# A change to a kernel

A Trainium2 kernel in raw Bass. Each change is traced through the code before it is run; then its result is given, and at the end why.

## The inputs

From the reference program:

~~~python
D_MODEL = 1024
BATCH = 1
SEQ = 256
DEPTH = 2
GRID_W = 64
MEM_LEN = 256
HEAD_DIM = 64
DA_HEADS = 4
DA_VDIM = 2 * HEAD_DIM
DA_QK = DA_HEADS * 2 * HEAD_DIM
DA_V = DA_HEADS * DA_VDIM
Q_BLOCK = 128
NA_HEADS = 8
NA_W = NA_HEADS * HEAD_DIM
NA_WIN_ROWS = 8
NA_WIN_COLS = 16
NA_QCOLS = 16
NA_KCOLS = 32
SC_W = 512
SC_K = 3
N_BRANCH = 3
BRANCH_W = 512
IN_SPLITS = (DA_QK, DA_QK, DA_V, NA_W, NA_W, NA_W, SC_W, SC_W, SC_W, N_BRANCH * D_MODEL)
IN_COLS = 7680
XA_HEADS = 4
XA_DIM = D_MODEL // XA_HEADS
D_FF = 2816
FFN_K = 3
ROPE_THETA = 10000.0
LN_EPS = 1e-5
D_MIX = D_MODEL
GLA_HEADS = 4
GLA_DK = 64
GLA_DV = 128
GLA_QK = GLA_HEADS * GLA_DK
GLA_WIDTH = GLA_HEADS * GLA_DV
GLA_LOWRANK = 16
GLA_TAU = 16.0
GLA_CHUNK = 64
SSD_HEADS = 8
SSD_HEADDIM = 64
SSD_WIDTH = SSD_HEADS * SSD_HEADDIM
SSD_GROUPS = 2
SSD_STATE = 64
SSD_BC = SSD_GROUPS * SSD_STATE
SSD_CONV = 4
SSD_CONV_DIM = SSD_WIDTH + 2 * SSD_BC
SSD_CHUNK = 128
D_FF_2 = 3584
N_EXPERTS = 8
TOP_K = 2
EPS = 1e-6
def setup_inputs(seed=0):
    out = dict(first_inputs(seed))
    for name, value in second_inputs(seed + 1).items():
        if name != "x":
            out[name + "_2"] = value
    return out
def setup_inputs(seed=0):
    import zlib
    import numpy as np
    out = dict(_drawn_inputs(seed))
    spreads = {}
    factors = {'lam_q1': 3.766,
     'lam_q2': 4.191,
     'lam_k2': 5.825,
     'subln_g': 8.0,
     'rpb': 8.0,
     'ffn_conv_b': 7.385,
     'norm1_w_2': 3.745,
     'gla_a_b_2': 5.076,
     'gla_norm_w_2': 8.0,
     'conv_b_2': 6.269,
     'ssd_norm_w_2': 26.762,
     'norm2_w_2': 3.473,
     'final_norm_w_2': 23.072,
     'd_skip_2': 30.057}
    for name, (base, spread) in spreads.items():
        noise = np.random.default_rng([zlib.crc32(name.encode()), seed]).standard_normal(out[name].shape)
        drawn = base * np.exp(spread * noise) if base else spread * noise
        out[name] = __import__('jax').numpy.asarray(drawn.astype(out[name].dtype))
    for name, factor in factors.items():
        out[name] = (out[name] * factor).astype(out[name].dtype)
    return out
~~~

## The kernel

This version passes the check below. Parts that the changes do not touch are left out, as marked.

~~~python
import math
from contextlib import ExitStack, contextmanager
import numpy as np
import concourse.bass as bass
from concourse import mybir
F32 = mybir.dt.float32
F32R = mybir.dt.float32r
ALU = mybir.AluOpType
ACT = mybir.ActivationFunctionType
AX = mybir.AxisListType
P = 128
TOK = 256
D = 1024
KD = D // P
# ... lines 15 to 17 left out
CH = 2048
CW = CH // KD
# ... lines 20 to 22 left out
ETILES = EC // P
# ... lines 24 to 33 left out
    def __init__(self, eng, own, given=()):
        self.eng, self.own, self.last = eng, own, own
        self.here, self.followed = {s.name: 1 for s in given}, set()
    def now(self, sem):
        return self.here.get(sem.name, 0)
    def bump(self, sem, by=1):
        self.followed.add(sem.name)
        self.here[sem.name] = self.here.get(sem.name, 0) + by
    def next(self, sem, by=1):
        self.bump(sem, by)
        return self.now(sem)
    def count(self, sem):
        self.last = sem if sem is not None else self.own
        self.bump(self.last)
        return self.last
# ... lines 49 to 58 left out
C_ID, C_ROT, C_COS, C_SIN, C_TRI, C_BAN, C_DIAG, C_WIN, C_HALF, C_EPS1, C_EPS2, C_ONE, C_IOTA = (
    0, 128, 256, 512, 768, 896, 1024, 1152, 1216, 1218, 1219, 1220, 1221)
C_ALL = C_IOTA + P
A_LNG, A_LNB, A_SUB, A_SCW, A_FF, A_LAM0, A_LAM1, A_LAMV = 0, 24, 48, 49, 61, 149, 150, 151
A_ALL = A_LAMV + 256
B_N1, B_N2, B_ADA, B_AB, B_GN, B_CW, B_CB, B_DTB, B_ALOG, B_DS, B_SN = 0, 8, 16, 64, 66, 67, 91, 97, 105, 113, 117
# ... lines 65 to 95 left out
def program(nc, io):
    w_in, w_branch, w_mix, xa_q, xa_kv, xa_o, ffn_in, ffn_out = (
        io[n] for n in ("w_in", "w_branch", "w_mix_out", "xa_q", "xa_kv", "xa_o", "ffn_w_in", "ffn_w_out"))
    with ExitStack() as ctx:
        def sb(name, *shape, dt=F32):
            return ctx.enter_context(nc.sbuf_tensor(name, [P, *shape], dt))
        def sem(name):
            return ctx.enter_context(nc.semaphore(name))
        def tiles(ap, k):
            return ap.rearrange("p (k t) -> p k t", k=k)
        def spread(ap, k):
            return ap.rearrange("p (o t) -> p o t", o=1).broadcast_to([P, k, ap.shape[1]])
        ring_head = sb("ring_head", 6, CH)
        xT = sb("xT", KD, TOK)
        work = sb("work", 2 * CH)
        yT = tiles(work[:, 0:CH], KD)
        merged = tiles(work[:, CH:2 * CH], KD)
        bias = work[:, 0:3072].rearrange("p (h j c) -> p h j c", h=8, j=6)
        memT = sb("memT", KD, TOK)
        kb = sb("kb", 4, TOK)
# ... lines 116 to 120 left out
        probs = sb("probs", 2, 512)
        const = sb("const", C_ALL)
        ones = sb("ones", P)
# ... lines 124 to 126 left out
        std = sb("std", TOK)
# ... lines 128 to 137 left out
        dta, route, second = (sb(n, 2, 8) for n in ("dta", "route", "second"))
        cumt = sb("cumt", 24)
# ... lines 140 to 164 left out
        ident = const[:, C_ID:C_ID + P]
        rot = const[:, C_ROT:C_ROT + P]
        tri = const[:, C_TRI:C_TRI + P]
        half = [const[:, C_HALF + m:C_HALF + m + 1] for m in range(2)]
        eps1, eps2, one = (const[:, c:c + 1] for c in (C_EPS1, C_EPS2, C_ONE))
        banks = ctx.enter_context(nc.psum_tensor("bank", [P, 8, 512], F32))
        bank = [banks[:, b, :] for b in range(8)]
        alr = scores[:, 1, 0:TOK]
        half_kv = probsT[:, :, :, :, :].rearrange("p a b c t -> p (a b c t)")
        qe = [tiles(half_kv[:, 512 * m:512 * m + 512], 2) for m in range(2)]
        ke, ktail = (tiles(half_kv[:, c:c + 512], 2) for c in (1024, 1536))
        ktok = [hc[:, 2 * m:2 * m + 2, :] for m in range(2)]
        att = flat[:, 4096:5120].rearrange("p (a h t) -> p a h t", a=2, h=4)
        states = work[:, 0:768].rearrange("p (n j v) -> p n j v", n=3, j=2)
        cmg, btok, state = tiles(work[:, 768:1280], 2), work[:, 1280:1408], work[:, 1408:1920]
        osq = memT[:, 4:8, :]
        cme = memT[:, 0:4, :].rearrange("p k t -> p (k t)").rearrange("p (h t) -> p h t", h=8)
        cumr, ecum = flat[:, 0:CH], flat[:, 5120:6144]
        seg = flat[:, CH:2 * CH].rearrange("p (c h t) -> p c h t", c=2, h=8)
        xw = kb[:, 0:2, :].rearrange("p k t -> p (k t)")
        dtraw, dtabs, dt, aexp, wtail = (small[:, c:c + n] for c, n in ((0, 16), (16, 16), (32, 16), (48, 8), (56, 8)))
        logit, best, placef, pair = small[:, 0:16], small[:, 16:32], small[:, 32:48], small[:, 48:56]
        htok = work[:, CH:2 * CH].rearrange("p (t d) -> p t d", t=2)
        ye = memT[:, 4:8, :].rearrange("p k t -> p (k t)")
        select, weigh = (tiles(kb[:, i, :], 2) for i in range(2))
# ... lines 190 to 195 left out
        bank_full = [sem(f"bank_full{b}") for b in range(8)]
        bank_free = [sem(f"bank_free{b}") for b in range(8)]
        tensor_step, vector_step, scalar_step, pool_step = (sem(n + "_step") for n in ("tensor", "vector", "scalar", "pool"))
        inputs_in, mem_in, par_in, bias_in, par2_in = (sem(n) for n in ("inputs_in", "mem_in", "par_in", "bias_in", "par2_in"))
        windows_out = sem("windows_out")
        x_ready, y_ready, mean_ready, centred = sem("x_ready"), sem("y_ready"), sem("mean_ready"), sem("centred")
        x_pieces, y_pieces = sem("x_pieces"), sem("y_pieces")
# ... lines 203 to 207 left out
        heads_ready, merged_ready, lam_dot, lam_exp = sem("heads_ready"), sem("merged_ready"), sem("lam_dot"), sem("lam_exp")
# ... lines 209 to 219 left out
            "part_hi", "part_done", "gate_silu", "turn_ready", "turned", "eact_hi_ready", "eact_ready"))
        gather_full, gather_hi, gather_free = sem("gather_full"), sem("gather_hi"), sem("gather_free")
# ... lines 222 to 234 stand in the diff
            return (7 + 2 * c) % SLOTS
        def fills(u):
            return range(4 * (u // 3) + u % 3, 4 * (u // 3) + u % 3 + 1 + u % 3 // 2)
        def gate_rows(k):
            n, br = (k - 12) // 3, (0, 2, 1)[(k - 12) % 3]
# ... lines 240 to 246 stand in the diff
                with f.trip(per):
# ... lines 248 to 400 left out
        def _(pe):
            f = Follow(pe, tensor_step, free)
            turn, spent = [0], []
            def mm(out, lhsT, rhs, start, stop, done=None, **kw):
                ins = nc.tensor.matmul(out, lhsT, rhs, start=start, stop=stop, **kw)
                if done is not None:
                    ins.then_inc(f.count(done), 1)
                elif spent:
                    ins.then_inc(f.count(w_used[spent.pop()]), 1)
            def chunk(k=KD, n=CW, slot=None, pieces=1):
                s = turn[0] % SLOTS if slot is None else slot
                turn[0] += 1
                pe.wait_ge(w_loaded[s], f.next(w_loaded[s], 16 * pieces))
                return tiles(ring(s)[:, 0:k * n], k), s
            def open_bank(b):
                pe.wait_ge(bank_free[b], f.now(bank_free[b]))
                f.bump(bank_free[b])
            def piece(t, pieces, ready):
                if t == 6:
                    pe.wait_ge(ready, f.next(ready))
                elif t % 2 == 0:
                    pe.wait_ge(pieces, f.next(pieces))
            def by_features(b, x, w, k, done, normed=False):
# ... lines 424 to 430 stand in the diff
                w, s = chunk(k)
                open_bank(b)
                by_features(b, x, w, k, bank_full[b], normed)
                spent.append(s)
            def tokens(b, x):
                w, s = chunk()
                open_bank(b)
                for j in range(2):
                    for t in range(KD):
                        mm(bank[b][:, j * CW:(j + 1) * CW], x[:, t, j * P:(j + 1) * P], w[:, t, :],
                           t == 0, t == KD - 1, bank_full[b] if (j, t) == (1, KD - 1) else None)
                spent.append(s)
# ... lines 443 to 452 left out
            def taken(b):
                pe.wait_ge(bank_free[b], f.now(bank_free[b]))
# ... lines 455 to 533 left out
            for l in range(DEPTH):
                with f.trip(LAYER1):
# ... lines 536 to 650 left out
                    f.bump(x_ready)
                    ffn(FF1 // CW, FFN1_TRIP)
# ... lines 653 to 656 left out
            f.bump(x_ready)
            f.bump(x_pieces, 3)
# ... lines 659 to 684 stand in the diff
                    for j in range(4):
                        ins = nc.tensor.transpose(bank[2 + t][:, j * P:(j + 1) * P], qb[:, j, t * P:(t + 1) * P], ident)
                    ins.then_inc(f.count(bank_full[2 + t]), 1)
# ... lines 688 to 711 stand in the diff
                        h = 2 * j + m
                        for a in range(2):
                            at = m * TOK + a * P
                            mm(bank[j][:, at:at + P], va[:, a, h * P:(h + 1) * P], att[:, a, h, :], True, False,
                               skip_group_check=True)
                            for n in range(max(1, 2 * a), 2 * a + 2):
# ... lines 718 to 767 stand in the diff
                var_piece(3)
                spread_rstd()
                if l == 0:
                    ffn(FF2 // CW, FFN2_TRIP)
                else:
                    w, s = chunk(KD, 8)
                    open_bank(0)
# ... lines 775 to 781 left out
                    for q in range(4):
                        open_bank(4 + q)
                        for i in range(4):
                            ins = nc.tensor.transpose(bank[4 + q][:, i * P:(i + 1) * P],
# ... lines 786 to 885 left out
        def _(dve):
# ... lines 887 to 889 left out
            def pairs(b):
                return tiles(bank[b][:, :], 2)
            def take(b, dst, src=None):
                dve.wait_ge(bank_full[b], f.next(bank_full[b]))
                v.tensor_copy(dst, pairs(b) if src is None else src).then_inc(f.count(bank_free[b]), 1)
# ... lines 895 to 1095 left out
            def rms_gain(l, which, done=None):
                v.scalar_tensor_tensor(gain[:, :], mods[:, l, 24 * which + 8:24 * which + 16], 1.0,
                                       par2[l][:, 8 * which:8 * which + 8], ALU.add, ALU.mult).then_inc(f.count(done), 1)
            def add_gated(l, which, n, b, done):
                for i in range(2):
                    k = 2 * n + i
                    v.scalar_tensor_tensor(xT[:, k, :], pairs(b)[:, i, :], mods[:, l, 24 * which + 16 + k:24 * which + 17 + k],
                                           xT[:, k, :], ALU.mult, ALU.add).then_inc(f.count(done if i else vector_step), 1)
            dve.wait_ge(par2_in, f.next(par2_in, 80))
            for l in range(DEPTH):
                v.tensor_tensor(mods[:, l, :], mods[:, l, :], par2[l][:, B_ADA:B_ADA + 48], ALU.add).then_inc(f.count(vector_step), 1)
            for l in range(DEPTH):
                p2 = par2[l]
# ... lines 1109 to 1121 stand in the diff
                for tap in (3, 2, 1, 0):
                    s = 3 - tap
                    for j in range(6):
                        w = p2[:, B_CW + 6 * tap + j:B_CW + 6 * tap + j + 1]
                        if s == 0:
                            ins = v.tensor_scalar(dst[j], raw[j], w, p2[:, B_CB + j:B_CB + j + 1], ALU.mult, ALU.add)
                        else:
# ... lines 1129 to 1138 stand in the diff
                v.scalar_tensor_tensor(dt, dtraw, 0.0, dtabs, ALU.max, ALU.add).then_inc(f.count(vector_step), 1)
                dve.wait_ge(f.last, f.now(f.last))
                v.scalar_tensor_tensor(dta[:, :, :], tiles(dt, 2), -1.0, spread(aexp, 2), ALU.mult, ALU.mult).then_inc(f.count(dta_ready), 1)
                dve.wait_ge(decay_ln, f.next(decay_ln))
                v.scalar_tensor_tensor(z, z, 0.0, tiles(scores[:, 0, :], 2), ALU.min, ALU.subtract).then_inc(f.count(vector_step), 1)
# ... lines 1144 to 1146 left out
                run = probs[:, 0, :].rearrange("p (n c) -> p n c", c=64)
                zc = z.rearrange("p j (n c) -> p (j n) c", c=64)
                for n in range(8):
                    ins = v.tensor_tensor_scan(run[:, n, :], one.to_broadcast([P, 64]), zc[:, n, :], 0.0, ALU.mult, ALU.add)
                ins.then_inc(f.count(vector_step), 1)
# ... lines 1152 to 1157 stand in the diff
                v.scalar_tensor_tensor(qs, qa[:, 0:2, :], 0.125, grow2, ALU.mult, ALU.mult).then_inc(f.count(vector_step), 1)
                v.tensor_tensor(ke, qa[:, 2:4, :], shrink, ALU.mult).then_inc(f.count(vector_step), 1)
                dve.wait_ge(f.last, f.now(f.last))
                for m in range(2):
# ... lines 1162 to 1210 stand in the diff
                dve.wait_ge(bank_full[1], f.next(bank_full[1]))
                for c in range(2):
# ... lines 1213 to 1246 stand in the diff
                    if l == 0 and n in (1, 2):
                        split_low(n - 1, n - 1)
                rms_gain(l, 1)
                normed(xT, gain, mods[:, l, 24:32] if l == 0 else None)
                if l == 0:
                    dense(lambda p, i: f.bump(gate_full[p]), FF2 // CW, FFN2_TRIP)
                else:
                    take(0, tiles(logit, 2), tiles(bank[0][:, 0:16], 2))
# ... lines 1255 to 1261 left out
                    v.tensor_tensor(pair[:, 0:2], b2[:, :, 1], b2[:, :, 0], ALU.subtract).then_inc(f.count(route_in), 1)
# ... lines 1263 to 1369 left out
        def _(eng):
            f = Follow(eng, scalar_step, free)
            a = nc.scalar
            def take(b, dst, src=None):
                eng.wait_ge(bank_full[b], f.next(bank_full[b]))
                a.copy(dst, tiles(bank[b][:, :], 2) if src is None else src).then_inc(f.count(bank_free[b]), 1)
# ... lines 1376 to 1436 left out
            for _ in range(DEPTH):
                with f.trip(LAYER1):
# ... lines 1439 to 1483 left out
                    for k in range(KD):
                        ins = a.activation(xT[:, k, :], yT[:, k, :], ACT.Identity, bias=par[:, A_LNB + 8 + k:A_LNB + 9 + k])
                    ins.then_inc(f.count(x_ready), 1)
                    def silu_conv(p):
                        eng.wait_ge(conv_ready[p], f.next(conv_ready[p]))
                        a.activation(silu[:, p, :, :], conva[:, p, :, :], ACT.Silu).then_inc(f.count(silu_ready[p]), 1)
# ... lines 1490 to 1492 left out
            def silu_gate(p):
                a.activation(silu[:, p, :, :], tiles(bank[2 * p][:, :], 2), ACT.Silu).then_inc(f.count(silu_ready[p]), 1)
            f.bump(x_ready, -1)
            for l in range(DEPTH):
                if l == 0:
                    norm(eps2, xT, x_ready, False)
                else:
                    norm(eps2, xT, added, True, (0, 2))
                biased(yT, mods[:, l, 0:8], y_pieces, y_ready)
                eng.wait_ge(conv_in, f.next(conv_in))
# ... lines 1503 to 1537 stand in the diff
                if l == 0:
                    biased(x_hi, mods[:, l, 24:32], x_hi_ready, x_hi_ready)
                    dense(silu_gate, FF2 // CW, FFN2_TRIP)
                else:
                    biased(yT, mods[:, l, 24:32], y_pieces, y_ready)
                    eng.wait_ge(route_in, f.next(route_in))
                    a.activation(pair[:, 0:2], pair[:, 0:2], ACT.Exp).then_inc(f.count(pair_exp), 1)
                    for q in range(4):
                        take(4 + q, htok[:, q // 2, 512 * (q % 2):512 * (q % 2) + 512], bank[4 + q][:, :])
                    def high(c, done):
                        kind, step, i = PARTS[c]
                        n = 2 * EC if kind != "down" else D * (min(2 * i + 2, ETILES) - 2 * i)
                        if done > 0:
                            eng.wait_ge(part_done, done)
# ... lines 1552 to 1647 left out
        for at, value in ((B_N1, columns(np.asarray(i["norm1_w_2"])[l])), (B_N2, columns(np.asarray(i["norm2_w_2"])[l])),
                          (B_ADA, columns(np.asarray(i["ada_b_2"])[l])), (B_AB, columns(np.asarray(i["gla_a_b_2"])[l])),
                          (B_GN, columns(np.asarray(i["gla_norm_w_2"])[l])), (B_CW, columns(np.asarray(i["conv_w_2"])[l])),
                          (B_CB, columns(np.asarray(i["conv_b_2"])[l])), (B_DTB, rows(np.asarray(i["dt_bias_2"])[l])),
                          (B_ALOG, rows(np.asarray(i["a_log_2"])[l])),
                          (B_DS, columns(np.repeat(np.asarray(i["d_skip_2"])[l], 64))),
# ... lines 1654 to 1660 left out
def kernel(**inputs):
# ... lines 1662 to 1665 left out
    io = {n: nc.dram_tensor(f"in_{n}", a.shape, F32, kind="ExternalInput").ap() for n, a in arrays.items()}
    io["out"] = nc.dram_tensor("outT", (D, TOK), F32, kind="ExternalOutput").ap()
    io["windows"] = nc.dram_tensor("windows", (DEPTH, 64, 8, 7, 127), F32, kind="Internal").ap()
# ... lines 1669 to 1671 left out
~~~

## The check

Each version is built for the chip and then run in the instruction-level simulator with its race detector on. The run must end, and the outputs must be finite and agree with the reference within bounds. A version can fail by a data race, a semaphore race, a deadlock, NaN or inf, wrong values, a read of memory that it has not written, or a refusal by the build. The simulator fills memory that was never written with NaN and refuses most reads of bytes that still belong to an earlier tile.

## Change 1, to the kernel above

~~~diff
--- before.py
+++ after.py
@@ -222,13 +222,14 @@
         ffn_summed, out_done = sem("ffn_summed"), sem("out_done")
         alr_ready, decay_in, decay_exp, decay_ln, cum_ready, cum_exp, gla_in = (sem(n) for n in (
             "alr_ready", "decay_in", "decay_exp", "decay_ln", "cum_ready", "cum_exp", "gla_in"))
-        normed_sq, normed_std = sem("normed_sq"), sem("normed_std")
+        normed_sq, normed_sum, normed_std, normed_inv, dt_in, gates_in = (sem(n) for n in (
+            "normed_sq", "normed_sum", "normed_std", "normed_inv", "dt_in", "gates_in"))
         conv_in, conv_silu, dt_ln, dta_ready, seg_ready, seg_exp, ssd_in, state_in = (sem(n) for n in (
             "conv_in", "conv_silu", "dt_ln", "dta_ready", "seg_ready", "seg_exp", "ssd_in", "state_in"))
         back_full, back_free, result_full, result_free, part_taken = (sem(n) for n in (
             "back_full", "back_free", "result_full", "result_free", "part_taken"))
-        proj_ready, pair_exp, pair_ready, route_in, chosen_ready, crowd_ready, select_ready, final_step = (sem(n) for n in (
-            "proj_ready", "pair_exp", "pair_ready", "route_in", "chosen_ready", "crowd_ready", "select_ready", "final_step"))
+        pair_exp, pair_ready, route_in, chosen_ready, crowd_ready, select_ready, final_step = (sem(n) for n in (
+            "pair_exp", "pair_ready", "route_in", "chosen_ready", "crowd_ready", "select_ready", "final_step"))
         free = w_used + bank_free + [result_free, down_done]
         block = ctx.enter_context(nc.Block())
         def ada_slot(c):
@@ -240,7 +241,7 @@
             return 8 * br + 2 * n
         def kpn(w):
             return w.rearrange("(k p) n -> p k n", p=P)
-        cuts = [[(1536, 16), (2832, 8)]] + [[(c, CW)] for c in (0, 256, 2064, 2320, 2576, 512, 768, 1024, 1280, 1552, 1808)]
+        cuts = [[(c, CW)] for c in (2064, 2320, 2576)] + [[(1536, 16), (2832, 8)]] + [[(c, CW)] for c in (0, 256, 512, 768, 1552, 1808, 1024, 1280)]
         def ffn_steps(up, down, n, engine, per, f):
             up(0, 0)
             for i in range((n - 1) // 2):
@@ -424,7 +425,7 @@
                 for j in range(2):
                     for t in range(k):
                         if normed and j == 0:
-                            piece(t, x_pieces, x_ready)
+                            piece(t, *((y_pieces, y_ready) if x is yT else (x_pieces, x_ready)))
                         mm(bank[b][:, j * TOK:(j + 1) * TOK], w[:, t, j * P:(j + 1) * P], x[:, t, :],
                            t == 0, t == k - 1, done if (j, t) == (1, k - 1) else None)
             def features(b, x, k=KD, normed=False):
@@ -659,26 +660,37 @@
             for l in range(DEPTH):
                 turn[0] = 0
                 norm_var((0, 2) if l else (4, 6))
+                for b in range(3):
+                    features(b, yT, normed=b == 0)
                 w, s = chunk(KD, 24, pieces=2)
                 open_bank(3)
                 for t in range(KD):
-                    piece(t, y_pieces, y_ready)
                     mm(bank[3][0:16, 0:TOK], w[:, t, 0:16], yT[:, t, :], t == 0, t == KD - 1)
                 for j in range(2):
                     for t in range(KD):
                         mm(bank[3][:, TOK + 8 * j:TOK + 8 * j + 8], yT[:, t, j * P:(j + 1) * P], w[:, t, 16:24],
                            t == 0, t == KD - 1, bank_full[3] if (j, t) == (1, KD - 1) else None)
                 spent.append(s)
-                for b in (0, 1, 2, 3, 0):
+                for b in range(2):
                     features(b, yT)
-                open_bank(1)
+                taken(3)
+                open_bank(2)
                 for j in range(2):
-                    mm(bank[1][:, j * TOK:(j + 1) * TOK], kb[0:16, 2 + l, j * P:(j + 1) * P], alr[0:16, :], True, True,
-                       bank_full[1] if j else None)
-                for b in (2, 3):
-                    tokens(b, yT)
-                for b in range(4):
-                    features(b, yT)
+                    mm(bank[2][:, j * TOK:(j + 1) * TOK], kb[0:16, 2 + l, j * P:(j + 1) * P], alr[0:16, :], True, True,
+                       bank_full[2] if j else None)
+                tokens(6, yT)
+                pe.wait_ge(dta_ready, f.next(dta_ready))
+                open_bank(5)
+                for c in range(2):
+                    mm(bank[5][:, 8 * c:8 * c + 8], tri, dta[:, c, :], True, True)
+                mm(bank[5][:, 16:24], ones[:, :], dta[:, 0, :], True, True, bank_full[5])
+                for q in range(4):
+                    open_bank(q)
+                    for i in range(4):
+                        c, h = q // 2, 4 * (q % 2) + i
+                        mm(bank[q][:, i * P:(i + 1) * P], dta[:, c, h:h + 1].to_broadcast([P, P]), tri, True, True,
+                           bank_full[q] if i == 3 else None)
+                tokens(7, yT)
                 pe.wait_ge(conv_silu, f.next(conv_silu))
                 for t in range(2):
                     open_bank(2 + t)
@@ -688,24 +700,36 @@
                 open_bank(1)
                 nc.tensor.transpose(bank[1][:, 0:P], ka[:, 0, 0:P], ident).then_inc(f.count(bank_full[1]), 1)
                 pe.wait_ge(gla_in, f.next(gla_in))
-                open_bank(1)
+                open_bank(0)
                 for t in range(2):
                     for j in range(2):
-                        ins = nc.tensor.transpose(bank[1][:, (2 * t + j) * P:(2 * t + j + 1) * P], ktail[:, j, t * P:(t + 1) * P], ident)
-                ins.then_inc(f.count(bank_full[1]), 1)
+                        ins = nc.tensor.transpose(bank[0][:, (2 * t + j) * P:(2 * t + j + 1) * P], ktail[:, j, t * P:(t + 1) * P], ident)
+                ins.then_inc(f.count(bank_full[0]), 1)
                 for a in range(2):
                     open_bank(2 + a)
                     for h in range(4):
                         mm(bank[2 + a][:, h * P:(h + 1) * P], ke[:, h // 2, a * P:(a + 1) * P],
                            qe[h % 2][:, h // 2, a * P:(a + 1) * P], True, True, bank_full[2 + a] if h == 3 else None)
-                taken(1)
+                pe.wait_ge(ssd_in, f.next(ssd_in))
+                open_bank(1)
+                for c in range(2):
+                    for g in range(2):
+                        mm(bank[1][:, (2 * c + g) * P:(2 * c + g + 1) * P], ka[:, 0, c * P:(c + 1) * P], cmg[:, g, c * P:(c + 1) * P],
+                           True, True, bank_full[1] if (c, g) == (1, 1) else None)
+                features(6, yT)
+                taken(0)
                 for j in range(2):
-                    open_bank(j)
+                    open_bank(4 + j)
                     for n in range(3):
                         for m in range(2):
                             h = 2 * j + m
-                            mm(bank[j][64 * m:64 * m + 64, n * P:(n + 1) * P], ktok[n % 2][:, n // 2, h * 64:h * 64 + 64],
-                               va[:, n // 2, h * P:(h + 1) * P], True, True, bank_full[j] if (n, m) == (2, 1) else None)
+                            mm(bank[4 + j][64 * m:64 * m + 64, n * P:(n + 1) * P], ktok[n % 2][:, n // 2, h * 64:h * 64 + 64],
+                               va[:, n // 2, h * P:(h + 1) * P], True, True, bank_full[4 + j] if (n, m) == (2, 1) else None)
+                pe.wait_ge(state_in, f.next(state_in))
+                open_bank(2)
+                mm(bank[2][:, :], btok, xw, True, True, bank_full[2])
+                features(7, yT)
+                taken(5)
                 for j in range(2):
                     open_bank(j)
                     for m in range(2):
@@ -718,50 +742,60 @@
                                 at = m * TOK + n * 64
                                 mm(bank[j][:, at:at + 64], states[:, n - 1, j, :], qe[m][:, j, n * 64:n * 64 + 64],
                                    False, n == 2 * a + 1, bank_full[j] if (m, n) == (1, 3) else None, skip_group_check=True)
-                pe.wait_ge(normed_sq, f.next(normed_sq))
-                for j in range(2):
-                    open_bank(4 + j)
-                    for m in range(2):
-                        mm(bank[4 + j][:, m * TOK:(m + 1) * TOK], ones[:, :], osq[:, 2 * j + m, :], True, True,
-                           bank_full[4 + j] if m else None)
-                pe.wait_ge(dta_ready, f.next(dta_ready))
-                for q in range(4):
-                    open_bank(q)
-                    for i in range(4):
-                        c, h = q // 2, 4 * (q % 2) + i
-                        mm(bank[q][:, i * P:(i + 1) * P], dta[:, c, h:h + 1].to_broadcast([P, P]), tri, True, True,
-                           bank_full[q] if i == 3 else None)
-                open_bank(0)
-                for c in range(2):
-                    mm(bank[0][:, 8 * c:8 * c + 8], tri, dta[:, c, :], True, True)
-                mm(bank[0][:, 16:24], ones[:, :], dta[:, 0, :], True, True, bank_full[0])
-                pe.wait_ge(ssd_in, f.next(ssd_in))
-                open_bank(1)
-                for c in range(2):
-                    for g in range(2):
-                        mm(bank[1][:, (2 * c + g) * P:(2 * c + g + 1) * P], ka[:, 0, c * P:(c + 1) * P], cmg[:, g, c * P:(c + 1) * P],
-                           True, True, bank_full[1] if (c, g) == (1, 1) else None)
-                pe.wait_ge(state_in, f.next(state_in))
-                open_bank(2)
-                mm(bank[2][:, :], btok, xw, True, True, bank_full[2])
                 pe.wait_ge(pair_ready, f.next(pair_ready))
                 for j in range(2):
-                    open_bank(j)
+                    open_bank(2 + j)
                     for i in range(2):
                         for m in range(2):
                             h = 4 * j + 2 * i + m
                             for c in range(2):
-                                out = bank[j][64 * m:64 * m + 64, i * TOK + c * P:i * TOK + (c + 1) * P]
+                                out = bank[2 + j][64 * m:64 * m + 64, i * TOK + c * P:i * TOK + (c + 1) * P]
                                 mm(out, vb[:, c, h * 64:h * 64 + 64], seg[:, c, h, :], True, c == 0, skip_group_check=True)
                             mm(out, state[:, h * 64:h * 64 + 64], cme[:, h, :], False, True,
-                               bank_full[j] if (i, m) == (1, 1) else None, skip_group_check=True)
+                               bank_full[2 + j] if (i, m) == (1, 1) else None, skip_group_check=True)
+                features(6, yT)
                 pe.wait_ge(normed_sq, f.next(normed_sq))
-                open_bank(4)
-                for j in range(4):
-                    mm(bank[4][:, 0:TOK], ones[:, :], hc[:, j, :], j == 0, j == 3, bank_full[4] if j == 3 else None)
+                for h in range(4):
+                    for t in range(2):
+                        mm(bank[4][:, 2 * h + t:2 * h + t + 1], osq[:, h, t * P:(t + 1) * P], ones[:, 0:1], True, True,
+                           normed_sum if (h, t) == (3, 1) else None)
+                pe.wait_ge(normed_sq, f.next(normed_sq))
+                for t in range(2):
+                    for j in range(4):
+                        mm(bank[5][:, t:t + 1], hc[:, j, t * P:(t + 1) * P], ones[:, 0:1], j == 0, j == 3,
+                           normed_sum if (j, t) == (3, 1) else None)
+                pe.wait_ge(normed_inv, f.next(normed_inv))
+                for j in range(2):
+                    open_bank(4 + j)
+                    for i in range(4):
+                        mm(bank[4 + j][:, i * P:(i + 1) * P], std[:, 16 + 4 * j + i:17 + 4 * j + i].to_broadcast([P, P]), ident, True, True,
+                           bank_full[4 + j] if i == 3 else None)
+                pe.wait_ge(normed_inv, f.next(normed_inv))
+                open_bank(3)
+                for t in range(2):
+                    mm(bank[3][:, t * P:(t + 1) * P], std[:, 24 + t:25 + t].to_broadcast([P, P]), ident, True, True,
+                       bank_full[3] if t else None)
+                features(7, yT)
+                def half_out(n, w, tops, begin, done=None):
+                    for t in tops:
+                        for j in range(2):
+                            last = done is not None and (t, j) == (tops[-1], 1)
+                            mm(bank[n][:, j * TOK:(j + 1) * TOK], w[:, t, j * P:(j + 1) * P], merged[:, t, :],
+                               begin and (t, j) == (tops[0], 0), done is not None and t == tops[-1], done if last else None,
+                               skip_group_check=True)
+                pe.wait_ge(merged_ready, f.next(merged_ready))
+                outs = []
+                for n in range(2):
+                    outs.append(chunk())
+                    open_bank(n)
+                    half_out(n, outs[n][0], range(4, 8), True)
                 pe.wait_ge(merged_ready, f.next(merged_ready))
                 for n in range(4):
-                    features(n, merged)
+                    if n < 2:
+                        half_out(n, outs[n][0], range(4), False, bank_full[n])
+                        spent.append(outs[n][1])
+                    else:
+                        features(n, merged)
                     f.bump(bank_free[n], -1)
                     if n:
                         var_piece(n - 1)
@@ -1109,13 +1143,8 @@
                 dve.wait_ge(f.last, f.now(f.last))
                 rms_gain(l, 0)
                 normed(xT, gain)
-                dve.wait_ge(bank_full[3], f.next(bank_full[3]))
-                v.tensor_tensor(tiles(dtraw, 2), tiles(bank[3][:, TOK:TOK + 16], 2), spread(p2[:, B_DTB:B_DTB + 8], 2), ALU.add).then_inc(f.count(vector_step), 1)
-                dve.wait_ge(f.last, f.now(f.last))
-                v.scalar_tensor_tensor(dtabs, dtraw, -1.0, dtraw, ALU.mult, ALU.max).then_inc(f.count(vector_step), 1)
-                v.tensor_copy(alr[0:16, :], bank[3][0:16, 0:TOK]).then_inc(f.count(bank_free[3]), 1)
-                for c, dst in enumerate([qa[:, 0:2, :], qa[:, 2:4, :], hc[:, 0:2, :], hc[:, 2:4, :], kb[:, 0:2, :]]):
-                    take(c % 4, dst)
+                for c, dst in enumerate([hc[:, 0:2, :], hc[:, 2:4, :], kb[:, 0:2, :]]):
+                    take(c, dst)
                 dve.wait_ge(f.last, f.now(f.last))
                 raw = [hc[:, j, :] for j in range(4)] + [kb[:, j, :] for j in range(2)]
                 dst = [qb[:, j, :] for j in range(4)] + [ka[:, j, :] for j in range(2)]
@@ -1129,10 +1158,17 @@
                             ins = v.scalar_tensor_tensor(dst[j][:, s:TOK], raw[j][:, 0:TOK - s], w, dst[j][:, s:TOK], ALU.mult, ALU.add)
                     ins.then_inc(f.count(conv_in if tap == 0 else vector_step), 1)
                     dve.wait_ge(f.last, f.now(f.last))
-                dve.wait_ge(bank_full[1], f.next(bank_full[1]))
+                dve.wait_ge(bank_full[3], f.next(bank_full[3]))
+                v.tensor_tensor(tiles(dtraw, 2), tiles(bank[3][:, TOK:TOK + 16], 2), spread(p2[:, B_DTB:B_DTB + 8], 2), ALU.add).then_inc(f.count(vector_step), 1)
+                dve.wait_ge(f.last, f.now(f.last))
+                v.scalar_tensor_tensor(dtabs, dtraw, -1.0, dtraw, ALU.mult, ALU.max).then_inc(f.count(dt_in), 1)
+                v.tensor_copy(alr[0:16, :], bank[3][0:16, 0:TOK]).then_inc(f.count(bank_free[3]), 1)
+                for c in range(2):
+                    take(c, qa[:, 2 * c:2 * c + 2, :])
+                dve.wait_ge(bank_full[2], f.next(bank_full[2]))
                 z = ka[:, 2:4, :]
                 for j in range(2):
-                    v.tensor_scalar(z[:, j, :], pairs(1)[:, j, :], p2[:, B_AB + j:B_AB + j + 1], None, ALU.add).then_inc(f.count(bank_free[1] if j else vector_step), 1)
+                    v.tensor_scalar(z[:, j, :], pairs(2)[:, j, :], p2[:, B_AB + j:B_AB + j + 1], None, ALU.add).then_inc(f.count(bank_free[2] if j else vector_step), 1)
                 dve.wait_ge(f.last, f.now(f.last))
                 v.scalar_tensor_tensor(tiles(scores[:, 0, :], 2), z, -1.0, z, ALU.mult, ALU.max).then_inc(f.count(decay_in), 1)
                 dve.wait_ge(dt_ln, f.next(dt_ln))
@@ -1152,6 +1188,26 @@
                 dve.wait_ge(f.last, f.now(f.last))
                 v.tensor_tensor(scores[:, 1, :].rearrange("p (n c) -> p n c", c=64), run[:, :, 63:64].broadcast_to([P, 8, 64]), run,
                                 ALU.subtract).then_inc(f.count(cum_ready), 1)
+                dve.wait_ge(conv_silu, f.next(conv_silu))
+                for g in range(2):
+                    v.tensor_scalar(cmg[:, g, :], ka[:, 1, :], half[g], None, ALU.mult).then_inc(f.count(ssd_in if g else vector_step), 1)
+                v.memset(att, 0.0).then_inc(f.count(vector_step), 1)
+                take(5, cumt[:, :], bank[5][:, 0:24])
+                dve.wait_ge(f.last, f.now(f.last))
+                v.scalar_tensor_tensor(wtail, cumt[:, 16:24], float(D), cumt[:, 0:8], ALU.mult, ALU.subtract).then_inc(f.count(vector_step), 1)
+                for q in range(4):
+                    if q < 2:
+                        dve.wait_ge(bank_full[q], f.next(bank_full[q]))
+                        cum = bank[q]
+                    else:
+                        cum = cumr[:, q * 512:(q + 1) * 512]
+                        take(q, cum, bank[q][:, :])
+                        dve.wait_ge(f.last, f.now(f.last))
+                    for i in range(4):
+                        c, h = q // 2, 4 * (q % 2) + i
+                        v.scalar_tensor_tensor(seg[:, c, h, :], cum[:, i * P:(i + 1) * P], cumt[:, 8 * c + h:8 * c + h + 1],
+                                               const[:, C_BAN:C_BAN + P], ALU.subtract, ALU.add).then_inc(
+                                                   f.count(seg_ready if (q, i) == (3, 3) else bank_free[q] if q < 2 and i == 3 else vector_step), 1)
                 dve.wait_ge(cum_exp, f.next(cum_exp))
                 grow2, shrink, tail = tiles(probs[:, 1, :], 2), tiles(scores[:, 0, :], 2), tiles(scores[:, 1, :], 2)
                 qs = tiles(probs[:, 0, :], 2)
@@ -1162,49 +1218,17 @@
                     v.tensor_scalar(qe[m], qs, half[m], None, ALU.mult).then_inc(f.count(vector_step), 1)
                 v.tensor_tensor(ktail, qa[:, 2:4, :], tail, ALU.mult).then_inc(f.count(gla_in), 1)
                 for t in range(2):
-                    take(2 + t, va[:, :, t * CW:(t + 1) * CW])
-                for c, dst in enumerate([gb[:, 0:2, :], gb[:, 2:4, :], gc[:, 0:2, :], gc[:, 2:4, :]]):
-                    take(c, dst)
-                v.memset(att, 0.0).then_inc(f.count(proj_ready), 1)
-                for t in range(2):
                     dve.wait_ge(bank_full[2 + t], f.next(bank_full[2 + t]))
                     v.tensor_tensor(tiles(vb[:, t, :], 8), tiles(bank[2 + t][:, :], 8),
                                     dt[:, 8 * t:8 * t + 8].rearrange("p (h o) -> p h o", o=1).broadcast_to([P, 8, 64]), ALU.mult).then_inc(f.count(bank_free[2 + t]), 1)
                 take(1, btok, bank[1][:, 0:P])
-                dve.wait_ge(bank_full[1], f.next(bank_full[1]))
+                dve.wait_ge(bank_full[0], f.next(bank_full[0]))
                 for m in range(2):
-                    v.tensor_scalar(ktok[m], pairs(1), half[m], None, ALU.mult).then_inc(f.count(bank_free[1] if m else vector_step), 1)
+                    v.tensor_scalar(ktok[m], pairs(0), half[m], None, ALU.mult).then_inc(f.count(bank_free[0] if m else vector_step), 1)
                 allow = const[:, C_DIAG:C_DIAG + P].bitcast(mybir.dt.uint32)
                 for a in range(2):
                     dve.wait_ge(bank_full[2 + a], f.next(bank_full[2 + a]))
                     v.copy_predicated(att[:, a, :, :], spread(allow, 4), tiles(bank[2 + a][:, :], 4)).then_inc(f.count(bank_free[2 + a]), 1)
-                for j in range(2):
-                    dve.wait_ge(bank_full[j], f.next(bank_full[j]))
-                    for n in range(3):
-                        new = bank[j][:, n * P:(n + 1) * P]
-                        if n == 0:
-                            ins = v.tensor_copy(states[:, 0, j, :], new)
-                        else:
-                            at = j * TOK + n * 64 + 63
-                            ins = v.scalar_tensor_tensor(states[:, n, j, :], states[:, n - 1, j, :], probs[:, 1, at:at + 1], new, ALU.mult, ALU.add)
-                        ins.then_inc(f.count(bank_free[j] if n == 2 else vector_step), 1)
-                        dve.wait_ge(f.last, f.now(f.last))
-                for j in range(2):
-                    take(j, merged[:, 2 * j:2 * j + 2, :])
-                dve.wait_ge(f.last, f.now(f.last))
-                v.tensor_tensor(osq, merged[:, 0:4, :], merged[:, 0:4, :], ALU.mult).then_inc(f.count(normed_sq), 1)
-                for q in range(4):
-                    take(q, cumr[:, q * 512:(q + 1) * 512], bank[q][:, :])
-                take(0, cumt[:, :], bank[0][:, 0:24])
-                dve.wait_ge(f.last, f.now(f.last))
-                for c in range(2):
-                    for h in range(8):
-                        at = (8 * c + h) * P
-                        v.scalar_tensor_tensor(seg[:, c, h, :], cumr[:, at:at + P], cumt[:, 8 * c + h:8 * c + h + 1],
-                                               const[:, C_BAN:C_BAN + P], ALU.subtract, ALU.add).then_inc(f.count(vector_step), 1)
-                v.scalar_tensor_tensor(wtail, cumt[:, 16:24], float(D), cumt[:, 0:8], ALU.mult, ALU.subtract).then_inc(f.count(seg_ready), 1)
-                for g in range(2):
-                    v.tensor_scalar(cmg[:, g, :], ka[:, 1, :], half[g], None, ALU.mult).then_inc(f.count(ssd_in if g else vector_step), 1)
                 dve.wait_ge(seg_exp, f.next(seg_exp))
                 v.tensor_tensor(tiles(xw, 8), tiles(vb[:, 0, :], 8), wtail.rearrange("p (h o) -> p h o", o=1).broadcast_to([P, 8, 64]),
                                 ALU.mult).then_inc(f.count(state_in), 1)
@@ -1213,34 +1237,55 @@
                     for g in range(2):
                         s = seg[:, c, 4 * g:4 * g + 4, :]
                         v.tensor_tensor(s, s, spread(bank[1][:, (2 * c + g) * P:(2 * c + g + 1) * P], 4), ALU.mult).then_inc(f.count(bank_free[1] if (c, g) == (1, 1) else vector_step), 1)
-                take(2, state, bank[2][:, :])
                 for g in range(2):
                     v.tensor_tensor(cme[:, 4 * g:4 * g + 4, :], tiles(ecum, 8)[:, 4 * g:4 * g + 4, :], spread(cmg[:, g, P:TOK], 4),
-                                    ALU.mult).then_inc(f.count(pair_ready if g else vector_step), 1)
-                dve.wait_ge(normed_std, f.next(normed_std))
-                v.reciprocal(osq[:, 0:2, :], osq[:, 0:2, :]).then_inc(f.count(vector_step), 1)
+                                    ALU.mult).then_inc(f.count(vector_step), 1)
                 for j in range(2):
-                    dve.wait_ge(bank_full[j], f.next(bank_full[j]))
+                    dve.wait_ge(bank_full[4 + j], f.next(bank_full[4 + j]))
+                    for n in range(3):
+                        new = bank[4 + j][:, n * P:(n + 1) * P]
+                        if n == 0:
+                            ins = v.tensor_copy(states[:, 0, j, :], new)
+                        else:
+                            at = j * TOK + n * 64 + 63
+                            ins = v.scalar_tensor_tensor(states[:, n, j, :], states[:, n - 1, j, :], probs[:, 1, at:at + 1], new, ALU.mult, ALU.add)
+                        ins.then_inc(f.count(bank_free[4 + j] if n == 2 else vector_step), 1)
+                        dve.wait_ge(f.last, f.now(f.last))
+                dve.wait_ge(bank_full[2], f.next(bank_full[2]))
+                v.tensor_copy(state, bank[2][:, :]).then_inc(f.count(pair_ready), 1)
+                f.bump(bank_free[2])
+                for j in range(2):
+                    take(j, merged[:, 2 * j:2 * j + 2, :])
+                dve.wait_ge(f.last, f.now(f.last))
+                v.tensor_tensor(osq, merged[:, 0:4, :], merged[:, 0:4, :], ALU.mult).then_inc(f.count(normed_sq), 1)
+                for j in range(2):
+                    dve.wait_ge(bank_full[2 + j], f.next(bank_full[2 + j]))
                     for i in range(2):
                         t = 2 * j + i
-                        v.scalar_tensor_tensor(merged[:, 4 + t, :], qb[:, t, :], p2[:, B_DS + t:B_DS + t + 1], pairs(j)[:, i, :],
-                                               ALU.mult, ALU.add).then_inc(f.count(bank_free[j] if i else vector_step), 1)
+                        v.scalar_tensor_tensor(merged[:, 4 + t, :], qb[:, t, :], p2[:, B_DS + t:B_DS + t + 1], pairs(2 + j)[:, i, :],
+                                               ALU.mult, ALU.add).then_inc(f.count(bank_free[2 + j] if i else vector_step), 1)
                 dve.wait_ge(f.last, f.now(f.last))
+                dve.wait_ge(gates_in, f.next(gates_in))
                 v.tensor_tensor(merged[:, 4:8, :], merged[:, 4:8, :], gc[:, :, :], ALU.mult).then_inc(f.count(vector_step), 1)
                 dve.wait_ge(f.last, f.now(f.last))
                 v.tensor_tensor(hc[:, :, :], merged[:, 4:8, :], merged[:, 4:8, :], ALU.mult).then_inc(f.count(normed_sq), 1)
-                v.reciprocal(osq[:, 2:4, :], osq[:, 2:4, :]).then_inc(f.count(vector_step), 1)
-                dve.wait_ge(f.last, f.now(f.last))
-                v.scalar_tensor_tensor(merged[:, 0:4, :], merged[:, 0:4, :], p2[:, B_GN:B_GN + 1], osq, ALU.mult, ALU.mult).then_inc(f.count(vector_step), 1)
-                dve.wait_ge(f.last, f.now(f.last))
-                v.tensor_tensor(merged[:, 0:4, :], merged[:, 0:4, :], gb[:, :, :], ALU.mult).then_inc(f.count(vector_step), 1)
-                dve.wait_ge(normed_std, f.next(normed_std))
-                v.reciprocal(std[:, :], std[:, :]).then_inc(f.count(vector_step), 1)
-                dve.wait_ge(f.last, f.now(f.last))
+                for at, n in ((4, 8), (12, 2)):
+                    dve.wait_ge(normed_std, f.next(normed_std))
+                    v.reciprocal(std[:, at + 12:at + 12 + n], std[:, at:at + n]).then_inc(f.count(normed_inv), 1)
+                for j in range(2):
+                    dve.wait_ge(bank_full[4 + j], f.next(bank_full[4 + j]))
+                    v.scalar_tensor_tensor(merged[:, 2 * j:2 * j + 2, :], merged[:, 2 * j:2 * j + 2, :], p2[:, B_GN:B_GN + 1], pairs(4 + j),
+                                           ALU.mult, ALU.mult).then_inc(f.count(bank_free[4 + j]), 1)
+                dve.wait_ge(bank_full[3], f.next(bank_full[3]))
                 for j in range(4):
-                    ins = v.scalar_tensor_tensor(merged[:, 4 + j, :], merged[:, 4 + j, :], p2[:, B_SN + j:B_SN + j + 1], std[:, :],
+                    ins = v.scalar_tensor_tensor(merged[:, 4 + j, :], merged[:, 4 + j, :], p2[:, B_SN + j:B_SN + j + 1], bank[3][:, 0:TOK],
                                                  ALU.mult, ALU.mult)
                 ins.then_inc(f.count(merged_ready), 1)
+                f.bump(bank_free[3])
+                for j in range(2):
+                    dve.wait_ge(gates_in, f.next(gates_in))
+                    m = merged[:, 2 * j:2 * j + 2, :]
+                    v.tensor_tensor(m, m, gb[:, 2 * j:2 * j + 2, :], ALU.mult).then_inc(f.count(merged_ready if j else vector_step), 1)
                 for n in range(4):
                     dve.wait_ge(bank_full[n], f.next(bank_full[n]))
                     add_gated(l, 0, n, n, added)
@@ -1503,35 +1548,43 @@
                 a.activation(qb[:, :, :], qb[:, :, :], ACT.Silu).then_inc(f.count(scalar_step), 1)
                 a.activation(ka[:, 0:2, :], ka[:, 0:2, :], ACT.Silu).then_inc(f.count(conv_silu), 1)
                 a.activation(aexp, par2[l][:, B_ALOG:B_ALOG + 8], ACT.Exp).then_inc(f.count(scalar_step), 1)
+                eng.wait_ge(dt_in, f.next(dt_in))
                 a.activation(dtabs, dtabs, ACT.Exp, scale=-1.0).then_inc(f.count(scalar_step), 1)
                 eng.wait_ge(decay_in, f.next(decay_in))
                 a.activation(scores[:, 0, :], scores[:, 0, :], ACT.Exp, scale=-1.0).then_inc(f.count(scalar_step), 1)
                 eng.wait_ge(f.last, f.now(f.last))
                 a.activation(dtabs, dtabs, ACT.Ln, bias=one).then_inc(f.count(dt_ln), 1)
                 a.activation(scores[:, 0, :], scores[:, 0, :], ACT.Ln, bias=one).then_inc(f.count(decay_ln), 1)
+                a.preload_act_table(ACT.Exp)
+                take(6, va[:, :, 0:CW])
                 eng.wait_ge(cum_ready, f.next(cum_ready))
                 a.activation(probs[:, 1, :], probs[:, 0, :], ACT.Exp).then_inc(f.count(scalar_step), 1)
                 a.activation(scores[:, 0, :], probs[:, 0, :], ACT.Exp, scale=-1.0).then_inc(f.count(scalar_step), 1)
                 a.activation(scores[:, 1, :], scores[:, 1, :], ACT.Exp).then_inc(f.count(cum_exp), 1)
-                a.preload_act_table(ACT.Silu)
-                eng.wait_ge(proj_ready, f.next(proj_ready))
-                a.activation(gb[:, :, :], gb[:, :, :], ACT.Silu).then_inc(f.count(scalar_step), 1)
-                a.activation(gc[:, :, :], gc[:, :, :], ACT.Silu).then_inc(f.count(scalar_step), 1)
-                a.preload_act_table(ACT.Sqrt)
-                for j in range(2):
-                    take(4 + j, osq[:, 2 * j:2 * j + 2, :])
-                eng.wait_ge(f.last, f.now(f.last))
-                a.activation(osq, osq, ACT.Sqrt, bias=eps2, scale=float(D // P)).then_inc(f.count(normed_std), 1)
                 eng.wait_ge(seg_ready, f.next(seg_ready))
                 a.activation(flat[:, CH:2 * CH], flat[:, CH:2 * CH], ACT.Exp).then_inc(f.count(scalar_step), 1)
                 a.activation(ecum, cumr[:, 1024:2048], ACT.Exp).then_inc(f.count(scalar_step), 1)
                 a.activation(wtail, wtail, ACT.Exp).then_inc(f.count(seg_exp), 1)
+                take(7, va[:, :, CW:2 * CW])
+                take(6, gc[:, 0:2, :])
+                take(7, gc[:, 2:4, :])
+                eng.wait_ge(f.last, f.now(f.last))
+                a.preload_act_table(ACT.Silu)
+                a.activation(gc[:, :, :], gc[:, :, :], ACT.Silu).then_inc(f.count(gates_in), 1)
+                take(6, gb[:, 0:2, :])
+                eng.wait_ge(f.last, f.now(f.last))
+                a.activation(gb[:, 0:2, :], gb[:, 0:2, :], ACT.Silu).then_inc(f.count(gates_in), 1)
                 a.preload_act_table(ACT.Sqrt)
-                take(4, std[:, :], bank[4][:, 0:TOK])
+                eng.wait_ge(normed_sum, f.next(normed_sum))
+                a.activation(std[:, 4:12], bank[4][:, 0:8], ACT.Sqrt, bias=eps2, scale=1.0 * D // P).then_inc(f.count(normed_std), 1)
+                eng.wait_ge(normed_sum, f.next(normed_sum))
+                a.activation(std[:, 12:14], bank[5][:, 0:2], ACT.Sqrt, bias=eps2, scale=2.0).then_inc(f.count(normed_std), 1)
+                a.preload_act_table(ACT.Silu)
+                take(7, gb[:, 2:4, :])
                 eng.wait_ge(f.last, f.now(f.last))
-                a.activation(std[:, :], std[:, :], ACT.Sqrt, bias=eps2, scale=2.0).then_inc(f.count(normed_std), 1)
+                a.activation(gb[:, 2:4, :], gb[:, 2:4, :], ACT.Silu).then_inc(f.count(gates_in), 1)
                 if l == 0:
-                    eng.wait_ge(merged_ready, f.now(merged_ready) + 1)
+                    eng.wait_ge(merged_ready, f.now(merged_ready) + 2)
                     split_high(0, 0)
                     split_high(1, 1)
                 norm(eps2, xT, added)
~~~

### Trace

1. Hunks in order.
 - Semaphores: `normed_sum`, `normed_inv`, `dt_in`, `gates_in` are added and `proj_ready` goes.
 - `cuts`: the weight columns are reordered.
 - `by_features`: the piece semaphores are chosen by `x is yT`.
 - PE: projections are spread among the GLA and SSD steps, on banks 0-7; the norm sums become columns of banks 4 and 5, and the output product is split by `half_out`.
 - DVE: the conv comes first; `cmg`, `cumt`, `seg` and `att` come earlier; states are read from banks 4 and 5, and pair sums from 2 and 3. Two `f.bump(bank_free[...])` lines appear.
 - ACT: it takes banks 6 and 7 into `va`, `gc` and `gb`, applies `Silu`, and forms roots in `std[:, 4:14]`.

2. Names. The new semaphores are created in the same hunk. The printed uses of `proj_ready`, one on DVE and one on ACT, are both removed. This closes.

3. Does the chunk order match? `cuts` now gives 2064, 2320, 2576, then the pair (1536,16)+(2832,8), then 0, 256, 512, 768, 1552, 1808, 1024, 1280. PE consumes features 0,1,2; `chunk(KD, 24, pieces=2)`; features 0,1; tokens 6; tokens 7; features 6,7,6,7. That is twelve on each side. ACT takes bank 6 to `va`, 7 to `va`, 6 and 7 to `gc`, 6 and 7 to `gb`. Columns 512/768 go to `va`, 1552/1808 to `gc` and 1024/1280 to `gb`, the old destinations. Matched.

4. Are the slots returned? `spent.append(s)` is popped by the next `mm` without `done`. After features(1) that is the first `alr` product; after tokens(6) the first `tri` product; after tokens(7), past the transposes, the first `ke` product; after the last features(7), the first `half_out` product. Every chunk has a later pop. The loader's lines are left out.

5. Does the piece wait keep its count? For `yT`, t = 0, 2, 4 each take one `y_pieces`, and t = 6 takes `y_ready`, exactly as the removed line did. Only b == 0 is normed. This closes.

6. Are the new small operands legal? The sums `osq[:, h, t*P:(t+1)*P]` with `ones[:, 0:1]` give 128 by 1 in bank 4, columns 0 to 7, and ACT reads `bank[4][:, 0:8]`. The SSD sum fills columns 0 and 1 of bank 5. ACT writes `std[:, 4:12]` and `std[:, 12:14]`. The reciprocals write `std[:, 16:24]` and `std[:, 24:26]`. PE reads 16+4j+i, that is 16..23, and 24+t, that is 24..25. Every column has a writer under a semaphore before its reader. The scale `1.0 * D // P` is 8.0, the earlier value.

7. What memory lies under the moved writes? The kernel prints `yT = tiles(work[:, 0:CH], KD)`, with CH = 2048, so `yT` holds work columns 0..2047, eight pieces of 256. It also prints `cmg, btok, state = tiles(work[:, 768:1280], 2), work[:, 1280:1408], work[:, 1408:1920]`, and `states = work[:, 0:768]`. So `cmg` covers `yT` pieces 3 and 4, `btok` and `state` cover parts of pieces 5 to 7, and `states` covers pieces 0 to 2. In the old order all projections came before any of these writes: DVE took the last `gc` piece before `btok`, and `cmg` came later still.

8. Question: is `yT` finished with when `cmg` is now written? The new DVE line is `v.tensor_scalar(cmg[:, g, :], ka[:, 1, :], half[g], ...)`, placed after `cum_ready` and `dve.wait_ge(conv_silu, ...)`. The latest PE fact known to DVE there is `bank_full[2]` from the `alr` product. PE issues `tokens(6, yT)` after that product, and `tokens(7, yT)` after the decay products.

 Could another wait cover it? `dt_ln` and `decay_ln` are incremented by ACT before its `take(6, ...)`, so they carry nothing about tokens(6). `conv_silu` is earlier still. The DVE wait on `bank_full[5]` comes after the `cmg` write. From PE's side, `dta_ready` is incremented before `cmg` is written, so it does not put tokens(7) after the write either.

 For tokens(7), t = 3 and t = 4 read work columns 768..1279. With g = 0 DVE writes 768..1023, and with g = 1 it writes 1024..1279. PE read and DVE write share those bytes with no ordering in either direction. The engines run independently and meet only through semaphores, as the Trainium skill's architecture page states. The suspicion becomes a finding: a data race in the first layer, on every schedule.

9. Do the later reads suffer too? After `pe.wait_ge(ssd_in, ...)`, PE runs `features(6, yT)` for columns 1552. That wait orders it after the `cmg` write, so pieces 3 and 4 already hold masked SSD values and `gc` would be wrong. DVE's `btok` write waits on its own `bank_full[1]`, posted before that features(6), so it is unordered with that read. `states` and `state` overlap the remaining features(7), (6), (7) calls. These are the same fault repeated.

10. Do the bank counts balance? Bank 0: PE opens conv, q, decay, `ktail` and the attention output, five; DVE frees five, and the last open is undone by `f.bump(bank_free[n], -1)`. Bank 1: six and six. Bank 5: three and three.

 Bank 2: opens are conv, `alr`, decay, transpose, `ke`, state and pair, seven. DVE increments for `hc`, `z`, `cumr`, `vb` and `att`, five, before the pair product. The state copy posts only `pair_ready`, then `f.bump(bank_free[2])`. `bump` is printed as a change of `followed` and `here`; it issues no increment.

 The pair's `open_bank(2)` therefore waits for a sixth release that DVE would post only after reading the pair product: a second fault, a hang. Bank 3 likewise lacks the release for the inverse-root product, read under `merged_ready`. A deadlock is on the path if the run continues.

11. Is bank 4 safe when written without `open_bank`? PE waits on `normed_sq`, which DVE posts after both `states` reads. ACT's read posts `normed_std`, DVE's reciprocal posts `normed_inv`, and PE waits on that before rewriting bank 4. Closed.

12. Ranking. The `cmg` write against the `yT` reads of tokens(6) and tokens(7) comes in layer 0, well before the pair product where the missing release stops PE. It is unordered however the engines are timed, and the race detector watches every access. The wrong gate values and the hang lie behind it. The forecast is a data race on the `work` columns shared by `yT` and `cmg`.

Verdict before the run: it fails with a data race (chance of passing: 3 in 100).

### Result

The version failed with a data race.

~~~text
RaceCondition: Single-core race (core 0)
WRITE(work) without proper synchronization with prior op READ(work) which is PE instruction #5782, but this WRITE is only synchronized with PE instructions through #5778.
Prior Instruction I-9224 :  PE Matmult out=[dt.float32@bank_set+3072:[[4096, 128], [1, 256]]] in=[dt.float32@ring_tail_set+768:[[6144, 128], [1, 256]], dt.float32@work_set+768:[[4096, 128], [1, 128]]] start_tensor_calc=False stop_tensor_calc=False tile_size=(128, 128) tile_position=(0, 0) 
Current Instruction I-24888 : DVE TensorScalarPtr wait:S[conv_silu]>=1 out=[dt.float32@work_set+768:[[4096, 128], [1, 256]]] in=[dt.float32@ka_set+256:[[1024, 128], [1, 256]], dt.float32@const_set+1216:[[1349, 128], [1, 1]]] op0=AluOpType.mult reverse0=False op1=AluOpType.bypass reverse1=False apply_transpose=False is_tensor_scalar_addr=False is_scalar_tensor_tensor=False is_tensor_tensor_scan=False negate_second_output=False  update:S[vector_step]++1
~~~

## Trying a fix

Step 8: I-24888, the `cmg` write at work+768, is ordered behind PE only through #5778; I-9224, #5782, is `tokens(6, yT)`, reading there into bank+3072 (bank 6). Moving the views into `merged` cures steps 8 and 9. Step 10's releases and unordered `va`, bank 5 need mending too.

~~~diff
--- before.py
+++ after.py
@@ -176,6 +176,6 @@
         ktok = [hc[:, 2 * m:2 * m + 2, :] for m in range(2)]
         att = flat[:, 4096:5120].rearrange("p (a h t) -> p a h t", a=2, h=4)
-        states = work[:, 0:768].rearrange("p (n j v) -> p n j v", n=3, j=2)
-        cmg, btok, state = tiles(work[:, 768:1280], 2), work[:, 1280:1408], work[:, 1408:1920]
+        states = work[:, CH + 512:CH + 1280].rearrange("p (n j v) -> p n j v", n=3, j=2)
+        cmg, btok, state = tiles(work[:, CH:CH + 512], 2), work[:, CH + 1280:CH + 1408], work[:, CH + 1536:2 * CH]
         osq = memT[:, 4:8, :]
         cme = memT[:, 0:4, :].rearrange("p k t -> p (k t)").rearrange("p (h t) -> p h t", h=8)
@@ -719,4 +719,5 @@
                 features(6, yT)
                 taken(0)
+                taken(7)
                 for j in range(2):
                     open_bank(4 + j)
@@ -729,4 +730,5 @@
                 open_bank(2)
                 mm(bank[2][:, :], btok, xw, True, True, bank_full[2])
+                f.bump(bank_free[2], -1)
                 features(7, yT)
                 taken(5)
@@ -765,5 +767,5 @@
                         mm(bank[5][:, t:t + 1], hc[:, j, t * P:(t + 1) * P], ones[:, 0:1], j == 0, j == 3,
                            normed_sum if (j, t) == (3, 1) else None)
-                pe.wait_ge(normed_inv, f.next(normed_inv))
+                pe.wait_ge(normed_inv, f.next(normed_inv, 2))
                 for j in range(2):
                     open_bank(4 + j)
@@ -771,9 +773,9 @@
                         mm(bank[4 + j][:, i * P:(i + 1) * P], std[:, 16 + 4 * j + i:17 + 4 * j + i].to_broadcast([P, P]), ident, True, True,
                            bank_full[4 + j] if i == 3 else None)
-                pe.wait_ge(normed_inv, f.next(normed_inv))
                 open_bank(3)
                 for t in range(2):
                     mm(bank[3][:, t * P:(t + 1) * P], std[:, 24 + t:25 + t].to_broadcast([P, P]), ident, True, True,
                        bank_full[3] if t else None)
+                f.bump(bank_free[3], -1)
                 features(7, yT)
                 def half_out(n, w, tops, begin, done=None):
@@ -1254,5 +1256,4 @@
                 dve.wait_ge(bank_full[2], f.next(bank_full[2]))
                 v.tensor_copy(state, bank[2][:, :]).then_inc(f.count(pair_ready), 1)
-                f.bump(bank_free[2])
                 for j in range(2):
                     take(j, merged[:, 2 * j:2 * j + 2, :])
@@ -1277,4 +1278,5 @@
                     v.scalar_tensor_tensor(merged[:, 2 * j:2 * j + 2, :], merged[:, 2 * j:2 * j + 2, :], p2[:, B_GN:B_GN + 1], pairs(4 + j),
                                            ALU.mult, ALU.mult).then_inc(f.count(bank_free[4 + j]), 1)
+                dve.wait_ge(f.last, f.now(f.last))
                 dve.wait_ge(bank_full[3], f.next(bank_full[3]))
                 for j in range(4):
@@ -1282,5 +1284,4 @@
                                                  ALU.mult, ALU.mult)
                 ins.then_inc(f.count(merged_ready), 1)
-                f.bump(bank_free[3])
                 for j in range(2):
                     dve.wait_ge(gates_in, f.next(gates_in))
@@ -1549,4 +1550,7 @@
                 a.activation(ka[:, 0:2, :], ka[:, 0:2, :], ACT.Silu).then_inc(f.count(conv_silu), 1)
                 a.activation(aexp, par2[l][:, B_ALOG:B_ALOG + 8], ACT.Exp).then_inc(f.count(scalar_step), 1)
+                for b, n in ((4, 2), (5, 3)):
+                    f.bump(bank_full[b], n)
+                    f.bump(bank_free[b], n)
                 eng.wait_ge(dt_in, f.next(dt_in))
                 a.activation(dtabs, dtabs, ACT.Exp, scale=-1.0).then_inc(f.count(scalar_step), 1)
~~~

The views now fit within `merged`, each dead before its columns are overwritten; SBUF does not grow. PE discounts the two missing releases, `taken(7)` covers `va`, both `normed_inv` posts precede the bank 5 overwrite, DVE waits before multiplying by `gb`, and ACT counts banks 4 and 5 before `htok`. The chief risk is DVE's starting counts on banks 4 and 5, which rest on left-out lines, so passing is likelier than not but uncertain. Chance of passing: 62 in 100.

The patched version passed the check.

The run confirms that the patched version passes; it was not run on a chip. Moving the views cures the race, because `yT` no longer shares bytes with them. The other hunks were not tested alone, so none is proven needed. `taken(7)` holds back the j = 0 state products too, which read only the first half of `va`, and both `normed_inv` posts now precede the bank 4 product: this orders more than those products need. The forecast's doubt about DVE's starting counts concerned left-out lines.

## Why change 1 failed

The rule comes from the message: a write must be synchronized with the earlier read of the same bytes. Before the change, `cmg` was written only after every projection had been taken, so the last `bank_full` waits on the projections protected these lines.

A chip would meet the same hazard. The Trainium skill's architecture page calls unsynced access to the same memory a real hazard.

The trace in hindsight. The forecast of the trace was right. Steps 7 and 8 decided it: the `work` overlap, and no wait that covers `tokens(6)`.

Step 9 is wrong that the `btok` write is unordered with `features(6, yT)`. `take(1, btok, bank[1][:, 0:P])` posts `bank_free[1]`, and PE's `open_bank(1)` ahead of that projection waits for this release. The write therefore comes first, and the projection reads an overwritten part of piece 5: wrong values, not a race.

Step 10 says "DVE increments for `hc`"; for bank 2 the destination is `kb[:, 0:2, :]`. Its count of five stands. The hang it draws was not run; the patched version lowers PE's counts for banks 2 and 3 instead of adding releases.

The trace missed, and no run showed alone, that the state products read `va` while ACT's `take(7, ...)` is unawaited, and that PE may rewrite bank 5 before ACT reads `bank[5][:, 0:2]`, since the first `normed_inv` covers only bank 4's root. It also missed that ACT's count of `bank_full[4]` and `bank_full[5]` no longer follows the layers before `htok` is taken, and that DVE multiplies by `gb` with no wait on its own product before it. The patch covers all four.

Steps 4 and 10 lean on left-out lines, for the loader and the initial semaphore counts.

To carry over. When reads of a buffer are moved later among other steps, list every view that shares bytes with it, and check that each write through such a view is ordered after the last read that needs the old contents of those bytes.
